# A change to a kernel

A Trainium2 kernel in raw Bass. Each change is traced through the code before it is run; then its result is given, and at the end why.

## The inputs

From the reference program:

~~~python
D_MODEL = 1024
BATCH = 1
SEQ = 512
DEPTH = 1
HEAD_DIM = 64
SWA_Q_HEADS = 8
SWA_KV_HEADS = 2
SWA_WINDOW = 128
FOX_HEADS = 8
BLOCK = 128
ROPE_THETA = 10000.0
N_EXPERTS = 32
TOP_K = 4
D_FF_EXPERT = D_MODEL
SWIGLU_LIMIT = 7.0
SWIGLU_ALPHA = 1.702
EPS = 1e-6
NEG = -1e30
ATTN_SCALE = HEAD_DIM ** -0.5
SWA_Q_W = SWA_Q_HEADS * HEAD_DIM
SWA_KV_W = SWA_KV_HEADS * HEAD_DIM
FOX_W = FOX_HEADS * HEAD_DIM
IN_SPLITS = (SWA_Q_W, SWA_KV_W, SWA_KV_W, FOX_W, FOX_W, FOX_W, FOX_HEADS, 2 * D_MODEL)
IN_W = SWA_Q_W + 2 * SWA_KV_W + 3 * FOX_W + FOX_HEADS + 2 * D_MODEL
kernel_name = "hybrid_swa_sink_fox_moe_block"
_drawn_inputs = setup_inputs
def setup_inputs(seed: int = 0) -> dict:
    key = jax.random.key(seed)
    ks = jax.random.split(key, 24)
    f32 = jnp.float32
    def nrm(k, shape, scale):
        return jax.random.normal(k, shape, f32) * scale
    L = DEPTH
    return {
        "x": nrm(ks[0], (BATCH, SEQ, D_MODEL), 1.0),
        "positions": (jnp.arange(SEQ, dtype=jnp.int32)[None, :]
                      + jax.random.randint(ks[1], (BATCH, 1), 0, 4096, dtype=jnp.int32)),
        "norm1_g": 1.0 + nrm(ks[2], (L, D_MODEL), 0.02),
        "w_in": nrm(ks[3], (L, D_MODEL, IN_W), D_MODEL ** -0.5),
        "b_forget": 3.0 + nrm(ks[4], (L, FOX_HEADS), 0.5),
        "b_gate": nrm(ks[5], (L, 2 * D_MODEL), 0.02),
        "q_norm_swa": 1.0 + nrm(ks[6], (L, HEAD_DIM), 0.02),
        "k_norm_swa": 1.0 + nrm(ks[7], (L, HEAD_DIM), 0.02),
        "sinks": nrm(ks[8], (L, SWA_Q_HEADS), 0.5),
        "q_norm_fox": 1.0 + nrm(ks[9], (L, HEAD_DIM), 0.02),
        "k_norm_fox": 1.0 + nrm(ks[10], (L, HEAD_DIM), 0.02),
        "w_o_swa": nrm(ks[11], (L, SWA_Q_W, D_MODEL), SWA_Q_W ** -0.5),
        "w_o_fox": nrm(ks[12], (L, FOX_W, D_MODEL), FOX_W ** -0.5),
        "w_out": nrm(ks[13], (L, D_MODEL, D_MODEL), D_MODEL ** -0.5),
        "norm2_g": 1.0 + nrm(ks[14], (L, D_MODEL), 0.02),
        "w_router": nrm(ks[15], (L, D_MODEL, N_EXPERTS), D_MODEL ** -0.5),
        "b_router": nrm(ks[16], (L, N_EXPERTS), 0.01),
        "w_gate_up": nrm(ks[17], (L, N_EXPERTS, D_MODEL, 2 * D_FF_EXPERT), D_MODEL ** -0.5),
        "b_gate_up": nrm(ks[18], (L, N_EXPERTS, 2 * D_FF_EXPERT), 0.01),
        "w_down": nrm(ks[19], (L, N_EXPERTS, D_FF_EXPERT, D_MODEL), D_FF_EXPERT ** -0.5),
        "b_down": nrm(ks[20], (L, N_EXPERTS, D_MODEL), 0.01),
    }
def setup_inputs(seed=0):
    import zlib
    import numpy as np
    out = dict(_drawn_inputs(seed))
    spreads = {}
    factors = {'b_gate': 4.408,
     'q_norm_swa': 3.457,
     'k_norm_swa': 3.969,
     'sinks': 31.057,
     'k_norm_fox': 3.563,
     'b_gate_up': 8.0,
     'b_down': 8.0}
    for name, (base, spread) in spreads.items():
        noise = np.random.default_rng([zlib.crc32(name.encode()), seed]).standard_normal(out[name].shape)
        drawn = base * np.exp(spread * noise) if base else spread * noise
        out[name] = __import__('jax').numpy.asarray(drawn.astype(out[name].dtype))
    for name, factor in factors.items():
        out[name] = (out[name] * factor).astype(out[name].dtype)
    return out
~~~

## The kernel

This version passes the check below. Parts that the changes do not touch are left out, as marked.

~~~python
from contextlib import ExitStack
import numpy as np
import concourse.bass as bass
from concourse import mybir
F32 = mybir.dt.float32
F32R = mybir.dt.float32r
BF16 = mybir.dt.bfloat16
I32 = mybir.dt.int32
ALU = mybir.AluOpType
ACT = mybir.ActivationFunctionType
AX = mybir.AxisListType
P = 128
HD = 64
ROPE_THETA = 10000.0
TOP_K = 4
LIMIT = 7.0
ALPHA = 1.702
EPS = 1e-6
NEG = -1e30
SCALE = HD ** -0.5
GW = 256
GROUP = 32
N_GROUPS = 3
SLOTS = GROUP * N_GROUPS
MAGIC = 12582912.0
TWO_PI = 2.0 * np.pi
C1 = 6.28125
C2 = float(np.float32(np.floor((TWO_PI - C1) * 2 ** 21) / 2 ** 21))
C3 = float(np.float32(TWO_PI - C1 - C2))
def bc(ap, axis, n):
    new = ap.unsqueeze(axis)
    shape = list(new.shape)
    shape[axis] = n
    return new.broadcast_to(shape)
def hybrid_block(nc, x, positions, norm1_g, w_in, b_forget, b_gate, q_norm_swa, k_norm_swa, sinks,
                 q_norm_fox, k_norm_fox, w_o_swa, w_o_fox, w_out, norm2_g, w_router, b_router,
                 w_gate_up, b_gate_up, w_down, b_down, out):
    T, D = x.shape[1:]
    NB, KD = T // P, D // P
    HF = b_forget.shape[1]
    HQ = sinks.shape[1]
    QW, FW = HQ * HD, HF * HD
    KV = (w_in.shape[2] - QW - 3 * FW - HF - 2 * D) // (2 * HD)
    KVW = KV * HD
    QKV = QW + 2 * KVW + 3 * FW
    E, F = w_gate_up.shape[1], w_down.shape[2]
    F2 = 2 * F
    assert (NB, KD, HQ, HF, KV, E, F, QKV) == (4, 8, 8, 8, 2, 32, 1024, 2304)
    KA, VA, QF = QW, QW + KVW, QW + 2 * KVW
    KF, VF = QF + FW, QF + 2 * FW
    FL, GATE = QKV, QKV + HF
    SWA_H, FOX_H = HQ + KV, 2 * HF
    N_QKV, N_GATE, N_O, N_OUT = QKV // GW, 2 * D // GW, D // GW, D // GW
    N_WIDE = N_QKV // 2
    QKV_OUT = N_WIDE + N_QKV % 2
    KH = KD // 2
    G_GATE, G_O = N_QKV, N_QKV + N_GATE
    G_OUT = G_O + N_O
    G_END = G_OUT + N_OUT
    SMALL, N_SMALL = 2 * GROUP, E // 2
    MAX_EXTRA = T * TOP_K // SMALL - 1
    LEVELS = -(-T // SMALL) - 1
    ITEMS = 2 * E + 2
    PAIRS = E // 2 - 1
    MAX_PAIRS = PAIRS + -(-MAX_EXTRA // 2)
# ... lines 66 to 70 left out
    with ExitStack() as ctx:
        base = (nc.sbuf_base + 63) // 64 * 64
# ... lines 73 to 75 left out
            def __init__(self, size):
                self.start, self.end = Region.top, Region.top + size
                self.at = self.start
                Region.top = self.end
                assert self.end <= nc.sbuf_usable_end, (self.end, nc.sbuf_usable_end)
            def rewind(self, offset=0):
                self.at = self.start + offset
            def put(self, name, shape, dt=F32):
                size = int(np.prod(shape[1:])) * (2 if dt == BF16 else 4)
                t = nc.alloc_sbuf_tensor_at(name, shape, dt, offset=self.at)
                Region.offset[name] = self.at
                self.at += (size + 31) // 32 * 32
                assert self.at <= self.end, (name, self.at - self.end)
                return t
        def in_place_of(old, name, shape, dt=F32):
            return nc.alloc_sbuf_tensor_at(name, shape, dt, offset=Region.offset[old])
        K = 1024
        stage, hold = Region(48 * K), Region(48 * K)
        xreg, r1, r2, work, const = Region(16 * K), Region(32 * K), Region(36 * K), Region(10 * K), Region(17 * K)
# ... lines 95 to 162 left out
        HN = SWA_H + FOX_H
# ... lines 164 to 172 left out
        tok_f = const.put("tok_f", [P, NB])
# ... lines 174 to 182 left out
        zeros = const.put("zeros", [P, E])
# ... lines 184 to 219 left out
        lg = in_place_of("mask_b", "lg", [P, NB, E])
        r_gt = in_place_of("iota_i", "r_gt", [P, NB, E])
        r_eq = in_place_of("g_sw", "r_eq", [P, NB, E])
        r_in = in_place_of("mx", "r_in", [P, NB, E])
        r_ex = in_place_of("den", "r_ex", [P, NB, E])
        put_even, put_even_b = in_place_of("upto", "put_even", [P, T], F32R), in_place_of("c_rows", "put_even_b", [P, T], F32R)
        put_odd = in_place_of("w_rt", "put_odd", [P, T], F32R)
        token_of = in_place_of("lgT", "token_of", [P, T])
        row_tab = r2.put("row_tab", [P, NB, E, 5], BF16)
        row_now = r2.put("row_now", [P, NB, 5], BF16)
        slot_tab = r2.put("slot_tab", [P, NB, E])
        experts = r2.put("experts", [1, ITEMS], I32)
        pairs = r2.put("pairs", [1, 1], I32)
        idx_g = r2.put("idx_g", [SLOTS, 1], I32)
        row_f = r2.put("row_f", [P, 2])
        put_row = r2.put("put_row", [P, 3])
        row_all = r2.put("row_all", [P, ITEMS, 2])
        slot_of = r2.put("slot_of", [P, 2, P])
        assert r2.at <= r2.start + 28 * K, r2.at - r2.start
        r2.at = y_at
        top8 = r2.put("top8", [P, NB, 8])
        need = r2.put("need", [P, NB])
        zsum = r2.put("zsum", [P, NB])
        sel_b = r2.put("sel_b", [P, NB, E], BF16)
        sign_b = r2.put("sign_b", [P, NB, E], BF16)
        slot_i = r2.put("slot_i", [P, 2, P], I32)
        token_i = r2.put("token_i", [P, T], I32)
        cnt = r2.put("cnt", [P, E])
        ext = r2.put("ext", [P, E])
        ext_in = r2.put("ext_in", [P, E])
        ext_ex = r2.put("ext_ex", [P, E])
# ... lines 251 to 266 left out
        pairs_f = r2.put("pairs_f", [1, 1])
        sel_f = r2.put("sel_f", [P, NB, SLOTS])
        assert r2.at <= y_end
        r2.rewind(28 * K)
# ... lines 271 to 273 left out
        dn_odd0 = r1.put("dn_odd0", [P, 4 * D])
        act_gu = r1.put("act_gu", [P, 2 * KD, SLOTS])
        act_g, act_u = act_gu[:, 0:KD, :], act_gu[:, KD:, :]
        act_s = r1.put("act_s", [P, KD, SLOTS])
        gate_all = r1.put("gate_all", [P, ITEMS, 2])
        xT_odd = r1.put("xT_odd", [P, KD, 2 * GROUP])
        ps = ctx.enter_context(nc.psum_tensor("ps", [P, 8, 512], F32))
        SUM_STEPS = (1, 3, 5, 6)
        SUM_BANKS = slice(6, 8)
        LAST_BANKS = (slice(0, 2), slice(2, 4), slice(6, 8), slice(4, 6))
        BIAS_BANKS = (4, 5, 6, 7)
        xT_a = ps[:, 6, 0:5 * SLOTS].rearrange("p (k s) -> p k s", k=5)
        xT_b = ps[:, 7, 0:3 * SLOTS].rearrange("p (k s) -> p k s", k=3)
        list_v = ps[:, 3, 0:10].rearrange("p (a n) -> p a n", a=2)
        cnt_col, order_row, big_ps = ps[0:E, 4, 64:65], ps[0:1, 0, 0:E], ps[:, 0, E:2 * E]
        extra_ps = ps[:, 3, 128:128 + 3 * E].rearrange("p (a x) -> p a x", a=3)
        h2_dram = nc.dram_tensor("h2_dram", (T, D), F32, kind="Internal").ap()
# ... lines 291 to 297 left out
        def sem(name):
            return ctx.enter_context(nc.semaphore(name))
# ... lines 300 to 334 left out
        bdn_ps, bdn_out = sem("bdn_ps"), sem("bdn_out")
        items_ready, slots_ready = sem("items_ready"), sem("slots_ready")
        ranked, order_ps, order_ready = sem("ranked"), sem("order_ps"), sem("order_ready")
        cnt_ps, gates0_ps, rows0_ready = sem("cnt_ps"), sem("gates0_ps"), sem("rows0_ready")
        extra_ready, extra_ps_done, tables = sem("extra_ready"), sem("extra_ps_done"), sem("tables")
        row_sum, gates_step = sem("row_sum"), sem("gates_step")
        sel_ready, list_ps, idx_ready, xg_in = sem("sel_ready"), sem("list_ps"), sem("idx_ready"), sem("xg_in")
        xT_ps, xT_ready = sem("xT_ps"), sem("xT_ready")
        gu_used = [sem(f"gu_used{q}") for q in range(KD // 2)]
        bank_done, gu_out, gu_biased = sem("bank_done"), sem("gu_out"), sem("gu_biased")
        g_ready, u_ready, sig_ready, gs_ready = sem("g_ready"), sem("u_ready"), sem("sig_ready"), sem("gs_ready")
        a_ready = sem("a_ready")
        dn_used = [sem(f"dn_used{j}") for j in (0, 1)]
        y_high, y_kept, put_ready = sem("y_high"), sem("y_kept"), sem("put_ready")
        sums_ps, sums_added, out_done = sem("sums_ps"), sem("sums_added"), sem("out_done")
        row_copied, turn = sem("row_copied"), sem("turn")
        sel_wide = sem("sel_wide")
        x_raw, token_ready = sem("x_raw"), sem("token_ready")
        def groups(i):
            return N_GROUPS - i % 2
        def groups_before(i):
            return 3 * i - i // 2
        def lists_before(i):
            return 2 * i - i // 2
        def counted(per_pair, at, pair):
            return at if pair is None else pair * per_pair + at
        def gu_chunk(k):
            return gu_head[:, k, :] if k < 6 else gu_tail[:, k - 6, :]
        def dn_chunk(i, j):
            return (dn_odd0, dn_odd1)[j][:, :] if i % 2 else dn_even[:, j, :]
        def gu_columns(k, j):
            return gu_chunk(k).rearrange("p (b n) -> p b n", b=4)[:, :, j * P:(j + 1) * P]
        def rows_of(i):
            return xT_odd[:, :, :] if i % 2 else xT[:, :, 0:groups(i) * GROUP]
        def every_second(t):
            return slice(t // 2 * 2 * P + t % 2, (t // 2 + 1) * 2 * P, 2)
        def every_fourth(t):
            return slice(t // 4 * 4 * P + t % 4, (t // 4 + 1) * 4 * P, 4)
        units = [(c, b, h) for c in reversed(range(NB)) for b in (1, 0) for h in range(8)]
        NU = len(units)
        NP = NU // 2
        QKT = [(s, j) for s in range(4) for j in range((HQ // 2, KV, HF // 2, HF // 2)[s])]
        QKT_BANK = (4, 5, 2, 3)
        def turned(s, j):
            bank = ps[:, QKT_BANK[QKT.index((s, j)) % 4], :].rearrange("p (c n) -> p c n", c=NB)
            c0 = (0, None, QF, KF)[s]
            own = k_dup[:, :, j].rearrange("p c a d -> p c (a d)") if s == 1 else tok[:, :, c0 + j * P:c0 + (j + 1) * P]
            return own, bank, (1.0, 1.0, g_fx[:, 0:1], g_fx[:, 1:2])[s]
        def width(n):
            c, fox, _ = units[n]
            return (c + 1) * P if fox else min(c + 1, 2) * P
        BLOCKS = NU // 8
        def scale_steps(u):
            return 1 if u == BLOCKS - 1 else 2 if width(8 * u + 8) <= 2 * P else 4
        def first_step(u):
            return 4 * u + (6 if u < BLOCKS - 2 and scale_steps(u) == 2 else 5)
        def steps_before(u):
            return sum(scale_steps(at) for at in range(u))
        def scale_step(p):
            u = (p - 1) // 4 - 1
            s = p - first_step(u)
            return (u, s) if 0 <= u < BLOCKS - 1 and 0 <= s < scale_steps(u) else None
        def scale_columns(u, s):
            n = 4 // scale_steps(u)
            return slice(s * n * P, (s + 1) * n * P), slice((4 - n) * P, 4 * P), 5 if u == BLOCKS - 1 else 4
        def high_after(p):
            for u in range(BLOCKS - 1):
                if p == first_step(u) + scale_steps(u):
                    return u
            return None
        def heads_of(u):
            c, fox, _ = units[8 * u]
            return slice(4 * fox, 4 * fox + 4), slice(c * P, (c + 1) * P)
# ... lines 408 to 446 left out
            def load_gu(e, q):
                src = w_gu_v[e, q] if isinstance(e, int) else w_gu_v[bass.ds(e, 1), q].rearrange("a p n -> (a p) n")
                two = gu_head[:, 2 * q:2 * q + 2, :] if q < 3 else gu_tail[:, :, :]
                sp.dma_start(two.rearrange("p a n -> p (a n)"), src).then_inc(gu_in[q], 16)
            def load_dn(e, i, j):
                src = w_dn_v[e, j] if isinstance(e, int) else w_dn_v[bass.ds(e, 1), j].rearrange("a p n -> (a p) n")
                sp.dma_start(dn_chunk(i, j), src).then_inc(dn_in[i % 2][j], 16)
# ... lines 454 to 471 left out
            def gu_free(q, i, pair=None):
                if q < KD // 2 - 1:
                    sp.wait_ge(gu_used[q], counted(2, i, pair))
                else:
                    sp.wait_ge(bank_done, counted(5, groups_before(i), pair))
# ... lines 477 to 495 left out
        def _(pool):
            steps = [0]
            def then(ins):
                steps[0] += 1
                ins.then_inc(pool_step, 1)
                pool.wait_ge(pool_step, steps[0])
# ... lines 502 to 519 left out
            g.affine_select(out=upto[:, 0:P], in_=upto[:, 0:P], compare_op=ALU.is_ge, fill=0.0,
                            base=0, pattern=[[1, P]], channel_multiplier=-1)
            g.affine_select(out=before_b[:, :], in_=before_b[:, :], compare_op=ALU.is_gt, fill=0.0,
                            base=0, pattern=[[1, P]], channel_multiplier=-1)
            g.affine_select(out=mask_b[:, 0, :], in_=mask_b[:, 0, :], compare_op=ALU.is_gt, fill=NEG,
                            base=0, pattern=[[1, P]], channel_multiplier=-1)
            g.affine_select(out=mask_b[:, 1, :], in_=mask_b[:, 1, :], compare_op=ALU.is_ge, fill=NEG,
                            base=0, pattern=[[-1, P]], channel_multiplier=1)
            for row in range(0, P, 32):
                then(g.affine_select(out=c_pick[:, :], in_=c_pick[:, :], compare_op=ALU.not_equal, fill=1.0,
                                     base=-row, pattern=[[-1, HF]], channel_multiplier=1))
            g.tensor_copy(c_pick_r[:, :], c_pick[:, :])
            g.iota(iota_i[:, :], pattern=[[1, P]], base=0, channel_multiplier=0)
            then(g.iota(tok_i[:, :], pattern=[[P, NB]], base=0, channel_multiplier=1))
            g.tensor_copy(iota_f[:, :], iota_i[:, :])
            g.tensor_copy(tok_f[:, :], tok_i[:, :]).then_inc(consts, 1)
            for j in range(LEVELS):
                g.memset(levels[:, j:j + 1], float(SMALL * (j + 1)))
            g.memset(limits[:, 0:E:2], float(T - SLOTS))
            g.memset(limits[:, 1:E:2], float(T - SMALL))
            g.memset(first_place[:, :], 0.0)
# ... lines 541 to 548 left out
            for c in range(NB):
                pool.wait_ge(hs_var, c + 1)
                g.tensor_tensor(hs_r[:, c, :], hs_sum[:, c, :], minus_half[:, c, :], ALU.pow).then_inc(hs_rstd, 1)
            for u in range(BLOCKS):
                pool.wait_ge(rden_done, u + 1)
                if u >= 2:
                    pool.wait_ge(rden_ps, steps_before(u - 1))
                g.tensor_copy(rden_wide[:, u % 2], bc(rden[:, 8 * u:8 * u + 8], 2, HD)).then_inc(den_ready, 1)
            pool.wait_ge(group_done, G_END)
            g.iota(slot_i[:, 0, :], pattern=[[0, 2], [1, 2 * GROUP]], base=0, channel_multiplier=0)
            then(g.iota(slot_i[:, 1, :], pattern=[[0, 4], [1, GROUP]], base=2 * GROUP, channel_multiplier=0))
            g.tensor_copy(slot_of[:, :, :], slot_i[:, :, :]).then_inc(slots_ready, 1)
            pool.wait_ge(var_ready, 2)
            g.tensor_tensor(rstd[:, 1, :], ssq[:, 1, :], minus_half[:, 0, 0:NB], ALU.pow).then_inc(rstd_ready, 1)
            pool.wait_ge(logits_ps, 1)
            then(g.iota(token_i[:, :], pattern=[[1, T]], base=0, channel_multiplier=0))
            then(g.tensor_copy(token_of[:, :], token_i[:, :]))
            def gather(i):
                n = 2 * GROUP if i % 2 else SLOTS
                g.indirect_dma_start(out=xg[0:n, :], out_offset=None, in_=h2_dram[:, :],
                                     in_offset=bass.IndirectOffsetOnAxis(ap=idx_g[0:n, 0:1], axis=0)).then_inc(xg_in, 16)
            def put(table, n):
                g.tensor_scalar(table[:, :], token_of[:, :], put_row[:, n:n + 1], None, ALU.is_equal).then_inc(put_ready, 1)
            pool.wait_ge(h2_stored, 16 * NB)
            pool.wait_ge(idx_ready, 2)
            gather(1)
            pool.wait_ge(idx_ready, 3)
            pool.wait_ge(x_raw, 2)
            gather(2)
            pool.wait_ge(items_ready, 1)
            n_pairs = pool.value_load(pairs[0:1, 0:1], min_val=PAIRS, max_val=MAX_PAIRS)
            pool.wait_ge(bdn_ps, 8)
            g.memset(y_hi[2][:, :].bitcast(F32), 0.0)
            then(g.memset(y_lo[2][:, :].bitcast(F32), 0.0))
            g.tensor_copy(put_odd[:, :], y_lo[2][:, :].bitcast(F32)).then_inc(put_ready, 1)
            then(g.tensor_copy(put_row[:, 1:3], row_all[:, 0, :]))
            put(put_even, 1)
            put(put_even_b, 2)
            with pool.Fori(0, n_pairs) as pair:
                pool.wait_ge(idx_ready, pair * 2 + 4)
                pool.wait_ge(x_raw, pair * 2 + 3)
                pool.sem_inc(turn, 1)
                gather(1)
                pool.wait_ge(sums_ps, pair * 4 + 4)
                g.tensor_copy(put_row[:, 0:1], row_all[:, bass.ds(pair * 2 + 1, 1), 0:1].rearrange("p a n -> p (a n)"))
                g.tensor_copy(put_row[:, 1:3], row_all[:, bass.ds(pair * 2 + 2, 1), :].rearrange("p a n -> p (a n)")).then_inc(row_copied, 1)
                pool.wait_ge(row_copied, pair + 1)
                pool.sem_inc(turn, 1)
                put(put_odd, 0)
                put(put_even, 1)
                put(put_even_b, 2)
                pool.wait_ge(idx_ready, pair * 2 + 5)
                pool.wait_ge(x_raw, pair * 2 + 4)
                pool.sem_inc(turn, 1)
                gather(2)
            pool.wait_ge(sums_ps, n_pairs * 4 + 4)
            g.tensor_copy(put_row[:, 0:1], row_all[:, bass.ds(n_pairs * 2 + 1, 1), 0:1].rearrange("p a n -> p (a n)")).then_inc(row_copied, 1)
            pool.wait_ge(row_copied, n_pairs + 1)
            pool.sem_inc(turn, 1)
            put(put_odd, 0)
        @block.scalar
        def _(act):
            sc = nc.scalar
            act.dma_start(vec_rows[0:8, :], norm1_g[0].rearrange("(r c) -> r c", c=P)).then_inc(rows_in, 16)
            act.dma_start(vec_rows[8:16, :], norm2_g[0].rearrange("(r c) -> r c", c=P)).then_inc(rows_in, 16)
            act.dma_start(vec_rows[16:32, :], b_gate[0].rearrange("(r c) -> r c", c=P)).then_inc(rows_in, 16)
            act.dma_start(bgu_rows[:, :], b_gate_up[0]).then_inc(rows_in, 16)
            for c in range(NB):
                act.wait_ge(x_in[c], 16)
                sc.activation(hn_tok[:, c, :], x_tok[:, c, :], ACT.Square,
                              accum_out=ssq[:, 0, c:c + 1]).then_inc(squared, 1)
            def split_high(g):
                act.wait_ge(stage_in[g % 2], stage_waits[g])
                if g >= 2:
                    act.wait_ge(group_done, g - 1)
                sc.copy(st_h[:, g % 2], st_w[:, g % 2]).then_inc(split_hi, 1)
# ... lines 625 to 681 left out
            def keep_even_turned(m):
                act.wait_ge(pT_ps, m + 1)
                if m >= 2:
                    act.wait_ge(pv_done, m // 2)
                sc.copy(pT_sb[:, 0, 0:width(m)], ps[:, 4, 0:width(m)]).then_inc(pT_even, 1)
            def keep_rden(u, s):
                own, cols, bank = scale_columns(u, s)
                act.wait_ge(rden_ps, steps_before(u) + s + 1)
                act.wait_ge(o_scaled, steps_before(u))
                sc.copy(r_sb[:, own], ps[:, bank, cols]).then_inc(rden_out, 1)
            def keep_high(u):
                ks, cols = heads_of(u)
                act.wait_ge(o_scaled, steps_before(u + 1))
                sc.copy(oT_h[:, ks, cols], o_f[:, u % 2, :].rearrange("p (k n) -> p k n", k=4)).then_inc(oT_hi, 1)
# ... lines 696 to 722 left out
            def keep_odd(k):
                act.wait_ge(h2T_ps, k + 1)
                sc.activation(h2T[:, k, :], ps[:, 5, :], ACT.Identity,
                              scale=vcol[:, 8 + k:9 + k]).then_inc(h2T_out[1], 1)
# ... lines 727 to 744 left out
            sc.copy(sel_f[:, :, 0:2 * GROUP], sel[:, :, 0, 0:2 * GROUP])
            sc.copy(sel_f[:, :, 2 * GROUP:], sel[:, :, 1, 0:GROUP]).then_inc(sel_wide, 1)
            act.wait_ge(gateT_ps, 1)
            sc.copy(gateT[:, :], ps[:, 5, 0:P]).then_inc(gateT_ready, 1)
            def sigmoid(i, pair=None):
                s = slice(0, groups(i) * GROUP)
                act.wait_ge(g_ready, counted(2, i + 1, pair))
                if i > 0:
                    act.wait_ge(gs_ready, counted(2, i, pair))
                sc.activation(act_s[:, :, s], act_g[:, :, s], ACT.Sigmoid, scale=ALPHA).then_inc(sig_ready, 1)
            def weigh(i, pair=None):
                col = slice(i, i + 1) if pair is None else bass.ds(pair * 2 + i, 1)
                act.wait_ge(dn_used[1], counted(2, i + 1, pair))
                for a in (0,) if i % 2 else (0, 1):
                    ins = sc.activation(y_hi[i % 2 * 2 + a][:, :], ps[:, 5 - a, :], ACT.Identity,
                                        scale=gate_all[:, col, a:a + 1].rearrange("p a n -> p (a n)"))
                ins.then_inc(y_high, 1)
# ... lines 762 to 773 left out
        def _(dve):
            v = nc.vector
            steps = [0]
            def then(ins):
                steps[0] += 1
                ins.then_inc(dve_step, 1)
                dve.wait_ge(dve_step, steps[0])
            def split_low(g):
                dve.wait_ge(split_hi, g + 1)
                v.tensor_tensor(st_l[:, g % 2], st_w[:, g % 2], st_h[:, g % 2].bitcast(F32),
                                ALU.subtract).then_inc(split_lo, 1)
# ... lines 785 to 830 left out
            for part in (C1, C2, C3):
                then(v.scalar_tensor_tensor(out=ang[:, :, :], in0=ang_k[:, :, :], scalar=-part, in1=ang[:, :, :],
                                            op0=ALU.mult, op1=ALU.add))
            v.tensor_scalar(ang[:, :, :], ang[:, :, :], 3.1415925, -3.1415925, ALU.min, ALU.max).then_inc(ang_ready, 1)
            v.tensor_scalar(sink_neg[:, :], sink_bc[:, :], -1.0, None, ALU.mult)
            for g in range(2, G_GATE + 1):
# ... lines 837 to 843 left out
            v.scalar_tensor_tensor(out=fl_a[:, :, :], in0=fl[:, :, :], scalar=-1.0, in1=fl[:, :, :],
                                   op0=ALU.mult, op1=ALU.max).then_inc(fl_abs, 1)
            heads_a = [tok[:, c, 0:SWA_H * HD].rearrange("p (h d) -> p h d", d=HD) for c in range(NB)]
            heads_f = [tok[:, c, QF:QF + FOX_H * HD].rearrange("p (h d) -> p h d", d=HD) for c in range(NB)]
# ... lines 848 to 901 left out
            def finish_sums(u):
                c, b, _ = units[8 * u]
                dve.wait_ge(probs, 8 * u + 8)
                sums = den[:, 8 * u:8 * u + 8]
                if b == 0:
                    dve.wait_ge(snk_exp, u // 2 + 1)
                    then(v.tensor_tensor(sums, sums, snk[:, :], ALU.add))
                v.reciprocal(rden[:, 8 * u:8 * u + 8], sums).then_inc(rden_done, 1)
            def scale_heads(u, s):
                own, fox = scale_columns(u, s)[0], units[8 * u][1]
                if u >= 2 and s == 0:
                    dve.wait_ge(oT_ready, u - 1)
                dve.wait_ge(rden_out, steps_before(u) + s + 1)
                dve.wait_ge(pv_done, 4 * u + own.stop // P)
                v.tensor_tensor(o_f[:, u % 2, own], ps[:, 6 + fox, own], r_sb[:, own], ALU.mult).then_inc(o_scaled, 1)
            def keep_rest(u):
                ks, cols = heads_of(u)
                dve.wait_ge(oT_hi, u + 1)
                v.tensor_tensor(oT_l[:, ks, cols], o_f[:, u % 2, :].rearrange("p (k n) -> p k n", k=4),
                                oT_h[:, ks, cols].bitcast(F32), ALU.subtract).then_inc(oT_ready, 1)
            for p in range(NP + 1):
                if p < NP:
# ... lines 924 to 926 left out
                    dve.wait_ge(scores, p + 1)
                    v.tensor_reduce(mx[:, two], ps[:, bank:bank + 2, 0:w], AX.X, ALU.max).then_inc(maxed, 1)
                    dve.wait_ge(maxed, p + 1)
                    if b == 0:
# ... lines 931 to 943 left out
                if p >= 4 and p % 4 == 0:
                    finish_sums(p // 4 - 1)
                if scale_step(p - 1) is not None:
                    scale_heads(*scale_step(p - 1))
                if high_after(p - 1) is not None:
                    keep_rest(high_after(p - 1))
            scale_heads(BLOCKS - 1, 0)
            keep_rest(BLOCKS - 1)
            split_low(G_O + 1)
            def merge_low(j):
                dve.wait_ge(m_hi, j + 1)
                v.tensor_tensor(mT_l[:, j, :], merge_s[:, j % 2, :], mT_h[:, j, :].bitcast(F32),
                                ALU.subtract).then_inc(m_ready, 1)
# ... lines 957 to 976 left out
            def keep_even(k):
                dve.wait_ge(h2T_ps, k + 1)
                v.tensor_scalar(h2T[:, k, :], ps[:, 4, :], vcol[:, 8 + k:9 + k], None, ALU.mult).then_inc(h2T_out[0], 1)
            for m in range(N_OUT):
                if m + 1 < N_OUT:
                    split_low(G_OUT + m + 1)
                dve.wait_ge(group_done, G_OUT + m + 1)
                s, b0 = slice(m * GW, (m + 1) * GW), m % 2 * 2
                v.tensor_tensor(x_tok[:, :, s], x_tok[:, :, s],
                                ps[:, b0:b0 + 2, :].rearrange("p b (c n) -> p (b c) n", c=2), ALU.add).then_inc(x1_ready, 1)
                if m >= 1:
                    keep_even(2 * m - 2)
            keep_even(KD - 2)
            dve.wait_ge(x1_squared, N_OUT)
            v.tensor_reduce(ssq[:, 1, :], ssq_g[:, :, :].rearrange("p m c -> p c m"), AX.X, ALU.add).then_inc(x1_sum, 1)
            dve.wait_ge(x1_sum, 1)
            v.tensor_scalar(ssq[:, 1, :], ssq[:, 1, :], 1.0 / D, EPS, ALU.mult, ALU.add).then_inc(var_ready, 1)
            v.tensor_scalar(row_tab[:, :, :, 0], bc(zeros[:, :], 1, NB), tok_f[:, 0:1], None, ALU.add)
            for c in range(NB):
                v.memset(row_tab[:, c, :, 1], 1.0 * P * c)
            dve.wait_ge(lgT_ps, 1)
            v.tensor_copy(lgT[:, :], ps[:, 6, :]).then_inc(lgT_ready, 1)
            dve.wait_ge(rstd_ready, 2)
            dve.wait_ge(logits_ps, 1)
            for c in range(NB):
                ins = v.scalar_tensor_tensor(out=lg[:, c, :], in0=ps[:, 7, c * E:(c + 1) * E], scalar=rstd[:, 1, c:c + 1],
                                             in1=brt[:, :], op0=ALU.mult, op1=ALU.add)
            then(ins)
            for c in range(NB):
                ins = v.max(top8[:, c, :], lg[:, c, :])
            then(ins)
            least = bc(top8[:, :, TOP_K - 1], 2, E)
            v.tensor_tensor(r_ex[:, :, :], lg[:, :, :], bc(top8[:, :, 0], 2, E), ALU.subtract).then_inc(r_shifted, 1)
            v.tensor_tensor(r_eq[:, :, :], lg[:, :, :], least, ALU.is_equal)
            then(v.tensor_tensor(r_gt[:, :, :], lg[:, :, :], least, ALU.is_gt))
            v.tensor_reduce(need[:, :], r_gt[:, :, :], AX.X, ALU.add)
            for c in range(NB):
                ins = v.tensor_tensor_scan(r_in[:, c, :], r_eq[:, c, :], zeros[:, 0:E], 0.0, ALU.add, ALU.add)
            then(ins)
            then(v.tensor_scalar(need[:, :], need[:, :], -1.0, float(TOP_K), ALU.mult, ALU.add))
            then(v.tensor_tensor(r_in[:, :, :], r_in[:, :, :], bc(need[:, :], 2, E), ALU.is_le))
            then(v.tensor_tensor(r_eq[:, :, :], r_eq[:, :, :], r_in[:, :, :], ALU.mult))
            then(v.tensor_tensor(r_eq[:, :, :], r_eq[:, :, :], r_gt[:, :, :], ALU.add))
# ... lines 1020 to 1030 left out
            def item(i, pair):
                return slice(i, i + 1) if pair is None else bass.ds(pair * 2 + i, 1)
            def choose(i, e, pair=None):
                n = 1 if i % 2 else 2
                for c in range(NB):
                    ins = v.tensor_scalar(sel[:, c, 0:n], slot_of[:, 0:n, :], first_place[:, item(i, pair)],
                                          slot_tab[:, c, e], ALU.add, ALU.is_equal)
                ins.then_inc(sel_ready, 1)
            def pick(i, e, pair=None):
                dve.wait_ge(list_ps, counted(2, i, pair))
                v.tensor_copy(row_now[:, :, :], row_tab[:, :, bass.ds(e, 1), :].rearrange("p c a t -> p c (a t)"))
                choose(i, bass.ds(e, 1), pair)
            def keep_gates(i, pair=None):
                n = 1 if i % 2 else 2
                own_gates = gate_all[:, item(i, pair), 0:n].rearrange("p a n -> p (a n)")
                then_gates(v.tensor_reduce(own_gates, list_v[:, 0:n, 2:5], AX.X, ALU.add), i, 1, pair)
                then_gates(v.scalar_tensor_tensor(out=own_gates, in0=place_of[:, 0:n], scalar=low_place[:, item(i, pair)],
                                                  in1=own_gates, op0=ALU.is_ge, op1=ALU.mult), i, 2, pair)
                v.scalar_tensor_tensor(out=own_gates, in0=place_of[:, 0:n], scalar=end_place[:, item(i, pair)],
                                       in1=own_gates, op0=ALU.is_lt, op1=ALU.mult)
            def then_gates(ins, i, step, pair):
                ins.then_inc(gates_step, 1)
                dve.wait_ge(gates_step, counted(4, 2 * i + step, pair))
            def index(i, pair=None):
                n = 1 if i % 2 else 2
                dve.wait_ge(list_ps, counted(2, i + 1, pair))
                if i > 1:
                    dve.wait_ge(xg_in, counted(32, 16 * i - 16, pair))
                v.tensor_reduce(row_f[:, 0:n], list_v[:, 0:n, 0:2], AX.X, ALU.add).then_inc(row_sum, 1)
                dve.wait_ge(row_sum, counted(2, i + 1, pair))
                v.tensor_copy(idx_g[0:2 * GROUP, :], row_f[0:2 * GROUP, 0:1])
                if i % 2 == 0:
                    v.tensor_copy(idx_g[2 * GROUP:SLOTS, :], row_f[2 * GROUP:SLOTS, 1:2])
                v.tensor_copy(row_all[:, item(i, pair), 0:n].rearrange("p a n -> p (a n)"), row_f[:, 0:n]).then_inc(idx_ready, 1)
            def move_first_rows():
                dve.wait_ge(x_raw, 1)
                v.tensor_tensor(xT[:, 0:5, :], xT_a, bc(g2_near[:, 0:5], 2, SLOTS), ALU.mult)
                v.tensor_tensor(xT[:, 5:KD, :], xT_b, bc(g2_near[:, 5:KD], 2, SLOTS), ALU.mult).then_inc(xT_ready, 1)
            def turn_rows(i, pair=None):
                turned_rows = rows_of(i)
                dve.wait_ge(xg_in, counted(32, 16 * i, pair))
                if i > 1:
                    dve.wait_ge(bank_done, counted(5, groups_before(i - 1), pair))
                near = xg[:, :].rearrange("s (k p a) -> s p k a", p=P, a=2)
                for n in range(groups(i)):
                    s = slice(n * GROUP, (n + 1) * GROUP)
                    for q in range(4):
                        r = slice(q * GROUP, (q + 1) * GROUP)
                        ins = v.transpose(turned_rows[r, :, s].rearrange("r (k a) s -> r k a s", a=2),
                                          near[s, r].rearrange("s p k a -> s k a p"))
                ins.then_inc(x_raw, 1)
                dve.wait_ge(x_raw, counted(2, i + 1, pair))
                v.tensor_tensor(turned_rows, turned_rows, bc(g2_near[:, :], 2, groups(i) * GROUP), ALU.mult).then_inc(xT_ready, 1)
            def turn_out(i, pair=None):
                if i > 0:
                    dve.wait_ge(a_ready, counted(2, i, pair))
                for n in range(groups(i)):
                    dve.wait_ge(bank_done, counted(5, groups_before(i) + n + 1, pair))
                    ins = v.transpose(act_gu[:, :, n * GROUP:(n + 1) * GROUP].rearrange("p (b k) s -> p b k s", k=4),
                                      ps[:, n, :].rearrange("p (b r k) -> p b k r", b=4, k=4))
                ins.then_inc(gu_out, 1)
            def activate(i, e, pair=None):
                at = bgu[:, e, :] if isinstance(e, int) else bgu[:, bass.ds(e, 1), :].rearrange("p a j -> p (a j)")
                rows = slice(0, groups(i) * GROUP)
                dve.wait_ge(gu_out, counted(2, i + 1, pair))
                v.tensor_tensor(act_gu[:, :, rows], act_gu[:, :, rows], bc(at, 2, groups(i) * GROUP), ALU.add).then_inc(gu_biased, 1)
                dve.wait_ge(gu_biased, counted(2, i + 1, pair))
                v.tensor_scalar(act_g[:, :, rows], act_g[:, :, rows], LIMIT, None, ALU.min).then_inc(g_ready, 1)
                v.tensor_scalar(act_u[:, :, rows], act_u[:, :, rows], LIMIT, -LIMIT, ALU.min, ALU.max).then_inc(u_ready, 1)
                dve.wait_ge(sig_ready, counted(2, i + 1, pair))
                v.tensor_tensor(act_g[:, :, rows], act_g[:, :, rows], act_s[:, :, rows], ALU.mult).then_inc(gs_ready, 1)
                dve.wait_ge(gs_ready, counted(2, i + 1, pair))
                dve.wait_ge(u_ready, counted(2, i + 1, pair))
                if i > 0:
                    dve.wait_ge(dn_used[1], counted(2, i, pair))
                v.scalar_tensor_tensor(out=aT[:, :, rows], in0=act_u[:, :, rows], scalar=1.0, in1=act_g[:, :, rows],
                                       op0=ALU.add, op1=ALU.mult).then_inc(a_ready, 1)
            def keep_low(i, pair=None):
                col = slice(i, i + 1) if pair is None else bass.ds(pair * 2 + i, 1)
                dve.wait_ge(y_high, counted(2, i + 1, pair))
                for a in (0,) if i % 2 else (0, 1):
                    n = i % 2 * 2 + a
                    ins = v.scalar_tensor_tensor(out=y_lo[n][:, :], in0=ps[:, 5 - a, :],
                                                 scalar=gate_all[:, col, a:a + 1].rearrange("p a n -> p (a n)"),
                                                 in1=y_hi[n][:, :].bitcast(F32), op0=ALU.mult, op1=ALU.subtract)
                ins.then_inc(y_kept, 1)
            def add_sums(c, n, banks=SUM_BANKS):
                dve.wait_ge(sums_ps, n)
                v.tensor_tensor(x_tok[:, c, :].rearrange("p (h n) -> p h n", h=2), x_tok[:, c, :].rearrange("p (h n) -> p h n", h=2),
                                ps[:, banks, :], ALU.add).then_inc(sums_added, 1)
            def add_bias(h):
                for c in range(NB):
                    dve.wait_ge(bdn_ps, h * NB + c + 1)
                    v.tensor_tensor(x_tok[:, c, h * 512:(h + 1) * 512], x_tok[:, c, h * 512:(h + 1) * 512],
                                    ps[:, BIAS_BANKS[c], :], ALU.add).then_inc(bdn_out, 1)
# ... lines 1126 to 1137 left out
            then(v.reciprocal(zsum[:, :], zsum[:, :]))
            v.tensor_tensor(r_gt[:, :, :], r_ex[:, :, :], bc(zsum[:, :], 2, E), ALU.mult).then_inc(gates_ready, 1)
            index(0)
            dve.wait_ge(gates_ready, 1)
            then(v.tensor_copy(row_tab[:, :, :, 2], r_gt[:, :, :]))
            then(v.tensor_tensor(r_ex[:, :, :], r_gt[:, :, :], row_tab[:, :, :, 2], ALU.subtract))
            then(v.tensor_copy(row_tab[:, :, :, 3], r_ex[:, :, :]))
            v.tensor_tensor(row_tab[:, :, :, 4], r_ex[:, :, :], row_tab[:, :, :, 3], ALU.subtract).then_inc(rows0_ready, 1)
            dve.wait_ge(order_ps, 1)
            v.tensor_copy(experts[:, 0:E], order_row).then_inc(order_ready, 1)
# ... lines 1148 to 1230 left out
        def _(pe):
# ... lines 1232 to 1245 left out
            def rows_times_group(dst, xh, xl, wh, wl, waits):
                n = xh.shape[1]
                for k in range(n):
                    if waits:
                        pe.wait_ge(m_ready, k + 1)
                    pe.matmul(dst, xh[:, k], wh[:, k], start=(k == 0), stop=False)
                    pe.matmul(dst, xh[:, k], wl[:, k], start=False, stop=False)
                    ins = pe.matmul(dst, xl[:, k], wh[:, k], start=False, stop=(k == n - 1))
                return ins
            def group_times_rows(dst, wh, wl, xh, xl):
                n = wh.shape[1]
                for k in range(n):
                    pe.matmul(dst, wh[:, k], xh[:, k], start=(k == 0), stop=False)
                    pe.matmul(dst, wh[:, k], xl[:, k], start=False, stop=False)
                    ins = pe.matmul(dst, wl[:, k], xh[:, k], start=False, stop=(k == n - 1))
                return ins
            def token_group(bank, buffer, xh, xl, waits=False):
                for c in range(NB):
                    dst = ps[:, bank + c // 2, c % 2 * GW:(c % 2 + 1) * GW]
                    s = slice(c * P, (c + 1) * P)
                    ins = rows_times_group(dst, xh[:, :, s], xl[:, :, s], st_h[:, buffer], st_l[:, buffer],
                                           waits and c == 0)
                ins.then_inc(group_done, 1)
# ... lines 1269 to 1302 left out
            def gate_group(b):
                for d in (0, 1):
                    s = slice(d * P, (d + 1) * P)
                    ins = group_times_rows(ps[:, 2 * b + d, :], st_h[:, b, :, s], st_l[:, b, :, s], hT_h, hT_l)
                ins.then_inc(group_done, 1)
# ... lines 1308 to 1365 left out
            def unit_transposes(n):
                pe.wait_ge(probs, n + 1)
                if n >= 2:
                    pe.wait_ge((pT_even, pT_odd)[n % 2], n // 2)
                for kb in range(width(n) // P):
                    ins = pe.transpose(ps[:, 4 + n % 2, kb * P:(kb + 1) * P], p_sb[:, n % 4, kb * P:(kb + 1) * P], ident[:, :])
                ins.then_inc(pT_ps, 1)
# ... lines 1373 to 1386 left out
            def rden_columns(u, s):
                own, cols, bank = scale_columns(u, s)
                pe.wait_ge(den_ready, u + 1)
                for at in range(4 // scale_steps(u)):
                    h, c0 = own.start // HD + 2 * at, cols.start + at * P
                    ins = pe.transpose(ps[:, bank, c0:c0 + P], rden_wide[:, u % 2, h:h + 2, :].rearrange("p h d -> p (h d)"),
                                       ident[:, :])
                ins.then_inc(rden_ps, 1)
# ... lines 1395 to 1412 left out
                def part(d, branch, ks):
                    s = slice(d * P, (d + 1) * P)
                    bank = 2 * d + branch
                    for k in ks:
                        kk = 4 * branch + k
                        pe.matmul(ps[:, bank, :], st_h[:, G_O % 2, kk, s], oT_h[:, kk], start=(k == 0), stop=False)
                        pe.matmul(ps[:, bank, :], st_h[:, G_O % 2, kk, s], oT_l[:, kk], start=False, stop=False)
                        ins = pe.matmul(ps[:, bank, :], st_l[:, G_O % 2, kk, s], oT_h[:, kk], start=False, stop=(k == 3))
                    return ins
# ... lines 1422 to 1443 left out
            def turn_x1(m):
                pe.wait_ge(x1_ready, m + 1)
                for k in (2 * m, 2 * m + 1):
                    if k >= 2:
                        pe.wait_ge(h2T_out[k % 2], k // 2)
                    for c in range(NB):
                        ins = pe.transpose(ps[:, 4 + k % 2, c * P:(c + 1) * P], x_tok[:, c, k * P:(k + 1) * P], ident[:, :])
                    ins.then_inc(h2T_ps, 1)
            def route(m):
                for half in (0, 1):
                    pe.wait_ge(h2T_out[half], m + 1)
                if m % 2 == 0:
                    return
                for k in range(2 * m - 2, 2 * m + 2):
                    rows = slice(k % 4 * E, (k % 4 + 1) * E)
                    ins = pe.matmul(ps[rows, 6, :], w_rt[:, k, :], h2T[:, k, :], start=(m == 1), stop=(m == N_OUT - 1))
                if m == N_OUT - 1:
                    ins.then_inc(lgT_ps, 1)
# ... lines 1462 to 1478 left out
            def keep_warm(n):
                for _ in range(n):
                    pe.matmul(ps[:, 2, :], ones_b[:, :], warm_b[:, :], start=True, stop=True)
# ... lines 1482 to 1500 left out
            def lists(i, pair=None):
                pe.wait_ge(sel_ready, counted(2, i + 1, pair))
                if i > 0:
                    pe.wait_ge(idx_ready, counted(2, i, pair))
                for a in (0,) if i % 2 else (0, 1):
                    for c in range(NB):
                        ins = pe.matmul(list_v[:, a, :], sel[:, c, a, :], row_now[:, c, :], start=(c == 0), stop=(c == NB - 1))
                ins.then_inc(list_ps, 1)
            def first_rows(ks):
                pe.wait_ge(h2_ready, NB)
                pe.wait_ge(sel_wide, 1)
                for k in ks:
                    dst = xT_a[:, k, :] if k < 5 else xT_b[:, k - 5, :]
                    for c in range(NB):
                        ins = pe.matmul(dst, h2n[:, c, every_second(k)], sel_f[:, c, :], start=(c == 0), stop=(c == NB - 1))
                return ins
            def sums(parts, c, n, banks=SUM_BANKS):
                pe.wait_ge(sums_added, n)
                for at, (table, y) in enumerate(parts):
                    for half in (y_hi[y], y_lo[y]):
                        for h in (0, 1):
                            rows = slice(h * HD, (h + 1) * HD)
                            ins = pe.matmul(ps[:, banks, :][:, h], table[rows, c * P:(c + 1) * P], half[rows, :],
                                            start=(at == 0 and half is y_hi[y]),
                                            stop=(at == len(parts) - 1 and half is y_lo[y]))
                return ins
            def pair_sums(c, pair, banks=SUM_BANKS, added=None):
                if c == 0:
                    pe.wait_ge(y_kept, pair * 2 + 2)
                    pe.wait_ge(put_ready, pair * 3 + 3)
                ins = sums(((put_odd, 2), (put_even, 0), (put_even_b, 1)), c, pair * 4 + ((c if added is None else added) + 1), banks)
                ins.then_inc(sums_ps, 1)
            def bias_rows(h):
                pe.wait_ge(gateT_ready, 1)
                pe.wait_ge(gates_step, 1)
                pe.wait_ge(b_dn_in, 2 * 16 * NB)
                if h == 1:
                    pe.wait_ge(bdn_out, NB)
                for c in range(NB):
                    pe.matmul(ps[:, BIAS_BANKS[c], :], gateT[c * E:(c + 1) * E, :], b_dn[h][c * E:(c + 1) * E, :],
                              start=True, stop=True).then_inc(bdn_ps, 1)
            def gate_up(i, pair=None, last=False):
                pe.wait_ge(xT_ready, counted(2, i + 1, pair))
                if i > 0:
# ... lines 1545 to 1570 left out
            def extras():
                pe.wait_ge(extra_ready, 1)
                pe.wait_ge(gates_step, 3)
                for a, col in enumerate((x_expert, x_first, x_low)):
                    ins = pe.matmul(extra_ps[:, a, :], col[:, :].broadcast_to([E, P]), eyes[0:E, :], start=True, stop=True)
                ins.then_inc(extra_ps_done, 1)
# ... lines 1577 to 1634 left out
_INS = ["x", "positions", "norm1_g", "w_in", "b_forget", "b_gate", "q_norm_swa", "k_norm_swa", "sinks",
        "q_norm_fox", "k_norm_fox", "w_o_swa", "w_o_fox", "w_out", "norm2_g", "w_router", "b_router",
        "w_gate_up", "b_gate_up", "w_down", "b_down"]
def kernel(**inputs):
# ... lines 1639 to 1643 left out
    for name in _INS:
        a = _np.ascontiguousarray(inputs[name])
        arrays[f"in_{name}_dram"] = a
        args.append(nc.dram_tensor(f"in_{name}_dram", a.shape, mybir.dt.from_np(a.dtype), kind="ExternalInput").ap())
    args.append(nc.dram_tensor("out_0_dram", inputs["x"].shape, F32, kind="ExternalOutput").ap())
# ... lines 1649 to 1652 left out
~~~

## The check

Each version is built for the chip and then run in the instruction-level simulator with its race detector on. The run must end, and the outputs must be finite and agree with the reference within bounds. A version can fail by a data race, a semaphore race, a deadlock, NaN or inf, wrong values, a read of memory that it has not written, or a refusal by the build. The simulator fills memory that was never written with NaN and refuses most reads of bytes that still belong to an earlier tile.

## Change 1, to the kernel above

~~~diff
--- before.py
+++ after.py
@@ -232,6 +232,7 @@
         pairs = r2.put("pairs", [1, 1], I32)
         idx_g = r2.put("idx_g", [SLOTS, 1], I32)
         row_f = r2.put("row_f", [P, 2])
+        free = r2.put("free", [P, 2])
         put_row = r2.put("put_row", [P, 3])
         row_all = r2.put("row_all", [P, ITEMS, 2])
         slot_of = r2.put("slot_of", [P, 2, P])
@@ -347,7 +348,7 @@
         dn_used = [sem(f"dn_used{j}") for j in (0, 1)]
         y_high, y_kept, put_ready = sem("y_high"), sem("y_kept"), sem("put_ready")
         sums_ps, sums_added, out_done = sem("sums_ps"), sem("sums_added"), sem("out_done")
-        row_copied, turn = sem("row_copied"), sem("turn")
+        row_copied, turn, free_ready = sem("row_copied"), sem("turn"), sem("free_ready")
         sel_wide = sem("sel_wide")
         x_raw, token_ready = sem("x_raw"), sem("token_ready")
         def groups(i):
@@ -561,12 +562,13 @@
             pool.wait_ge(var_ready, 2)
             g.tensor_tensor(rstd[:, 1, :], ssq[:, 1, :], minus_half[:, 0, 0:NB], ALU.pow).then_inc(rstd_ready, 1)
             pool.wait_ge(logits_ps, 1)
-            then(g.iota(token_i[:, :], pattern=[[1, T]], base=0, channel_multiplier=0))
+            then(g.iota(token_i[:, :], pattern=[[1, T]], base=1, channel_multiplier=0))
             then(g.tensor_copy(token_of[:, :], token_i[:, :]))
-            def gather(i):
+            def gather(i, used=None):
                 n = 2 * GROUP if i % 2 else SLOTS
                 g.indirect_dma_start(out=xg[0:n, :], out_offset=None, in_=h2_dram[:, :],
-                                     in_offset=bass.IndirectOffsetOnAxis(ap=idx_g[0:n, 0:1], axis=0)).then_inc(xg_in, 16)
+                                     in_offset=bass.IndirectOffsetOnAxis(ap=idx_g[0:n, 0:1], axis=0),
+                                     bounds_check=used, oob_is_err=False).then_inc(xg_in, 16)
             def put(table, n):
                 g.tensor_scalar(table[:, :], token_of[:, :], put_row[:, n:n + 1], None, ALU.is_equal).then_inc(put_ready, 1)
             pool.wait_ge(h2_stored, 16 * NB)
@@ -588,7 +590,7 @@
                 pool.wait_ge(idx_ready, pair * 2 + 4)
                 pool.wait_ge(x_raw, pair * 2 + 3)
                 pool.sem_inc(turn, 1)
-                gather(1)
+                gather(1, T - 1)
                 pool.wait_ge(sums_ps, pair * 4 + 4)
                 g.tensor_copy(put_row[:, 0:1], row_all[:, bass.ds(pair * 2 + 1, 1), 0:1].rearrange("p a n -> p (a n)"))
                 g.tensor_copy(put_row[:, 1:3], row_all[:, bass.ds(pair * 2 + 2, 1), :].rearrange("p a n -> p (a n)")).then_inc(row_copied, 1)
@@ -600,7 +602,7 @@
                 pool.wait_ge(idx_ready, pair * 2 + 5)
                 pool.wait_ge(x_raw, pair * 2 + 4)
                 pool.sem_inc(turn, 1)
-                gather(2)
+                gather(2, T - 1)
             pool.wait_ge(sums_ps, n_pairs * 4 + 4)
             g.tensor_copy(put_row[:, 0:1], row_all[:, bass.ds(n_pairs * 2 + 1, 1), 0:1].rearrange("p a n -> p (a n)")).then_inc(row_copied, 1)
             pool.wait_ge(row_copied, n_pairs + 1)
@@ -991,7 +993,7 @@
             v.tensor_reduce(ssq[:, 1, :], ssq_g[:, :, :].rearrange("p m c -> p c m"), AX.X, ALU.add).then_inc(x1_sum, 1)
             dve.wait_ge(x1_sum, 1)
             v.tensor_scalar(ssq[:, 1, :], ssq[:, 1, :], 1.0 / D, EPS, ALU.mult, ALU.add).then_inc(var_ready, 1)
-            v.tensor_scalar(row_tab[:, :, :, 0], bc(zeros[:, :], 1, NB), tok_f[:, 0:1], None, ALU.add)
+            v.tensor_scalar(row_tab[:, :, :, 0], bc(zeros[:, :], 1, NB), tok_f[:, 0:1], 1.0, ALU.add, ALU.add)
             for c in range(NB):
                 v.memset(row_tab[:, c, :, 1], 1.0 * P * c)
             dve.wait_ge(lgT_ps, 1)
@@ -1058,9 +1060,16 @@
                     dve.wait_ge(xg_in, counted(32, 16 * i - 16, pair))
                 v.tensor_reduce(row_f[:, 0:n], list_v[:, 0:n, 0:2], AX.X, ALU.add).then_inc(row_sum, 1)
                 dve.wait_ge(row_sum, counted(2, i + 1, pair))
-                v.tensor_copy(idx_g[0:2 * GROUP, :], row_f[0:2 * GROUP, 0:1])
-                if i % 2 == 0:
-                    v.tensor_copy(idx_g[2 * GROUP:SLOTS, :], row_f[2 * GROUP:SLOTS, 1:2])
+                places = [(slice(0, 2 * GROUP), slice(0, 1))] + [(slice(2 * GROUP, SLOTS), slice(1, 2))] * (n - 1)
+                if pair is None:
+                    for rows, a in places:
+                        v.tensor_scalar(idx_g[rows, :], row_f[rows, a], -1.0, 0.0, ALU.add, ALU.max)
+                else:
+                    v.tensor_scalar(free[:, 0:n], row_f[:, 0:n], 0.5, 4.0 * T, ALU.is_lt, ALU.mult).then_inc(free_ready, 1)
+                    dve.wait_ge(free_ready, counted(2, i, pair))
+                    for rows, a in places:
+                        v.scalar_tensor_tensor(out=idx_g[rows, :], in0=row_f[rows, a], scalar=-1.0, in1=free[rows, a],
+                                               op0=ALU.add, op1=ALU.add)
                 v.tensor_copy(row_all[:, item(i, pair), 0:n].rearrange("p a n -> p (a n)"), row_f[:, 0:n]).then_inc(idx_ready, 1)
             def move_first_rows():
                 dve.wait_ge(x_raw, 1)
~~~

### Trace

1. The diff, hunk by hunk.
   - `free`, a `[P, 2]` F32 tensor, is put in `r2` between `row_f` and `put_row`. It takes 8 bytes, padded to 32.
   - A semaphore `free_ready` is added.
   - `token_i` now counts from 1, so `token_of` holds 1..512. `gather` takes `used`, passed as `bounds_check` with `oob_is_err=False`.
   - Pool's in-loop `gather(1, T - 1)` and `gather(2, T - 1)` use bound 511. The two gathers before the loop keep `used=None`.
   - `row_tab[:, :, :, 0]` becomes p + 1.
   - `index` writes `idx_g` as max(row - 1, 0) when `pair is None`. Otherwise it writes row - 1 plus `free`, with an increment of `free_ready` and a wait on it.

2. Space. The new tensor adds 32 bytes inside the part of `r2` asserted to be at most 28 KiB. The full total cannot be formed, because lines before it are left out, and the growth is small.

3. Row numbers. `tok_f[:, 0:1]` is p, and the second ALU stage adds the immediate 1.0, so the bf16 column 0 holds 1..128. All are exact in bf16, 128 being a power of two. Column 1 is 0, 128, 256 or 384. The sum in `row_f` is token + 1, from 1 to 512, and an unfilled slot sums to 0.
   Does the scatter side follow? `put` compares `token_of` (1..512) with `put_row`, copied from `row_all`, which is copied from `row_f`. Both sides moved by one. An unfilled slot (0) now matches no token, where before it matched token 0. For `first_rows`, tokens are selected by `sel_f`, not by row number, so item 0's input rows are unaffected.

4. Skipped rows. Would a gather that drops out-of-range rows leave NaN in `xg`? If items 1 and 2 take the `None` path, their indices are clamped to 0..511, and `gather(1)` writes rows 0..63 while `gather(2)` writes rows 0..95. Every row of `xg` is then filled before the first bounded gather. A skipped row keeps finite old data, and its table row is empty. That closes with the clamp `ALU.max` against 0.0, for items indexed without a pair.

5. Operands. `v.tensor_scalar(free[:, 0:n], row_f[:, 0:n], 0.5, 4.0 * T, ALU.is_lt, ALU.mult)` gives 2048 for a free slot and 0 otherwise. For a filled slot the index is token; for a free one it is 2047, above 511. In the `scalar_tensor_tensor`, `row_f[rows, a]` and `free[rows, a]` start on the same partition (0 or 64), so the Trainium skill's rule on two SBUF inputs in different quadrants is not broken. With n = 1 only column 0 is written and read; with n = 2, `places` has both entries.

6. The new wait, with numbers. Is the `free_ready` target right? The code is
   `... .then_inc(free_ready, 1)` under `else`, followed by `dve.wait_ge(free_ready, counted(2, i, pair))`. Here `counted` returns `pair * 2 + i`. The increment occurs only where `pair` is given, yet the target is the absolute number of the item, so calls with `pair is None` leave the count behind.
   `index(0)` is printed without a pair: it adds 1 to `row_sum` and `idx_ready` and nothing to `free_ready`. The target i would be right only if every item from 1 onward took the pair path.

7. Which items come before the loop? The DVE lines that call `index` for items 1 and 2 and for the loop are left out, so the printed counts must decide. Pool before its loop waits for `idx_ready` 2, issues `gather(1)`, waits for 3 and issues `gather(2)`. In the loop it waits for `pair * 2 + 4` and `pair * 2 + 5`. The first in-loop gather therefore serves item 3 and the second item 4. Those early gathers with `used=None` match items 1 and 2 indexed with no pair, as `index(0)` is.
   In `index`, the wait `row_sum >= counted(2, i + 1, pair)` is the item's own increment. For item 3 that target is 4, so `counted(2, i, pair)` is 3, whether the call is written with i = 3 and pair 0 or with i = 1 and a pair one higher.

8. First trip. Item 3: `free_ready` goes from 0 to 1 and DVE waits for 3. The only increment in the diff is DVE's own, and the next lies behind this wait in DVE's own stream. The value stays 1. On a later trip the target would still be two ahead: item 5 would be the third increment against 5. The first trip never gets there.
   What hangs with it: `idx_ready` stays at 3, so Pool stands at `pool.wait_ge(idx_ready, pair * 2 + 4)`, and the PE's sums for the pair wait on tables that never come. `n_pairs` is at least `PAIRS` = 15, so the loop is always entered.

9. Could the left-out calls pass a pair for items 1 and 2? Then the counts 1, 2, 3 would fit the targets. But those items' free slots would get index 2047, past the 512 rows of `h2_dram`, and Pool's first gathers pass no bound of their own (`used=None`).

10. Remaining places. `free` is rewritten at the next `index` only after the `idx_g` writes that read it; DVE issues both, and the `list_ps` and `row_sum` waits lie between. The two `idx_g` writes touch disjoint partitions, and `idx_ready` is on the later `row_all` copy, as before the change.

11. Forecast. The row shift, the table match and the skipped rows hold together. The certain fault is the `free_ready` target, two more than the increments that can have happened, in a wait by the only engine that increments it. DVE is expected to stop at item 3 and the kernel to deadlock. The index 2047 in Pool's first gathers ranks second, and only if the unseen prologue passes a pair.

Verdict before the run: it deadlocks (chance of passing: 4 in 100).

### Result

The version deadlocked.

~~~text
DeadlockException: Deadlock detected!
simulate(): machine quiescent with 6 timeline(s) still parked — deadlock:
  Core 0: DVE waits for an instruction of its own.
  The program has branches, so an instruction said to be still to come may never run.
  Core 0: DVE is stuck at I-2551 (TensorScalarPtr, kernel.py:1071): free_ready (Sem241) is 1 and must be >= 3. DVE I-2549 (TensorScalarPtr, kernel.py:1068) adds 1 on each pass of its loop, and DVE is stuck in that loop at I-2551; 1 more instruction would add to it.
  Core 0: SP is stuck at I-6151 (FusedRegOps, just before kernel.py:451): gu_used1 (Sem220) is 2 and must be >= 3. PE I-5524 (Matmult, kernel.py:1560) adds 1 on each pass of its loop, and PE is stuck in that loop at I-6229; 2 more instructions would add to it.
  Core 0: PE is stuck at I-6229 (FusedRegOps, just before kernel.py:1532): y_kept (Sem234) is 1 and must be >= 2. DVE I-2603 (TensorScalarPtr, kernel.py:1122) would add 1, but comes 22 instructions after I-2551, where DVE is stuck; 3 more instructions would add to it.
  Core 0: PL is stuck at I-714 (RegisterAlu, just before kernel.py:569): idx_ready (Sem215) is 3 and must be >= 4. DVE I-2552 (TensorCopy, kernel.py:1073) would add 1, but comes 2 instructions after I-2551, where DVE is stuck; 1 more instruction would add to it.
  Core 0: ACT is stuck at I-1402 (RegisterAlu, just before kernel.py:756): g_ready (Sem226) is 1 and must be >= 2. DVE I-2587 (TensorScalarPtr, kernel.py:1107) would add 1, but comes 14 instructions after I-2551, where DVE is stuck; 2 more instructions would add to it.
~~~

## Trying a fix

Steps 6 to 8 found it: DVE has `free_ready` 1 and needs 3, since items 0 to 2 never raise it. The target must count pair-path items only; `counted(2, i - 2, pair)` gives 1 for item 3. The other four engines follow from DVE; no other printed line waits on `free_ready`.

~~~diff
--- before.py
+++ after.py
@@ -1067,5 +1067,5 @@
                 else:
                     v.tensor_scalar(free[:, 0:n], row_f[:, 0:n], 0.5, 4.0 * T, ALU.is_lt, ALU.mult).then_inc(free_ready, 1)
-                    dve.wait_ge(free_ready, counted(2, i, pair))
+                    dve.wait_ge(free_ready, counted(2, i - 2, pair))
                     for rows, a in places:
                         v.scalar_tensor_tensor(out=idx_g[rows, :], in0=row_f[rows, a], scalar=-1.0, in1=free[rows, a],
~~~

Items 3 and 4 now wait for 1 and 2, the next trip's items for 3 and 4, each the item's own increment, so `free` is still written before it is read. No space or semaphore is added. What remains is code the deadlock hid: the bounded gathers, whose skipped rows should keep finite data, and left-out readers of the shifted row numbers. Neither shows a fault in the printed lines, so a pass is likely. Chance of passing: 88 in 100.

The patched version passed the check.

The run confirms the recounted target: every wait on `free_ready` was met and the outputs agreed with the reference; the patched version was not run on a chip. The patch cures the fault and adds no order beyond the change's own wait. It gives up nothing: bounded gathers, shifted row numbers and the clamp all stay, and passed together, none tested alone. No other printed line needs mending.

## Why change 1 failed

The deciding rule comes from the code: a wait's target must not exceed the increments that can come before it. `index` also waits on `list_ps` and `row_sum`, which every item raises, with or without a pair, so there an item number plus one is a true count. Its wait on `xg_in` already leaves out item 0, which has no gather: the target `16 * i - 16` counts the gathers from item 1 on. On a chip (not run) the wait could not be met either; the hang page of the Trainium skill lists unsatisfiable semaphore waits as a cause of hangs.

The trace in hindsight. The forecast was right. Step 8 decided it, on the arithmetic of steps 6 and 7.

Step 8 is false in a side remark: "the PE's sums for the pair wait on tables that never come". For pair 0 the target `pair * 3 + 3` is 3, and Pool's three increments of `put_ready` before its loop meet it. PE is parked on `y_kept`.

Step 7 inferred the left-out calls of `index` from Pool's waits; the count in the message confirms that items 1 and 2 added nothing. That also settles step 9: its out-of-bounds reading does not arise here, and the patched version, which changes only the wait's target, passes.

To carry over. When a new semaphore is incremented in only one branch of a helper, recount its wait targets from the calls that take that branch; an absolute item number taken from older semaphores overshoots by those of the items it counts that skipped the branch, here items 1 and 2.
